# A change to a kernel

A Trainium2 kernel in Tile for eight cores. Each change is traced through the code before it is run; then its result is given, and at the end why.

## The inputs

From the reference program:

~~~python
D_MODEL = 1024
BATCH = 1
SEQ = 1024
DEPTH = 1
DEC_BATCH = 1
DEC_SEQ = 512
PAST_LEN = 128
ATTN_WIDTH = D_MODEL // 2
CONV_WIDTH = D_MODEL - ATTN_WIDTH
HEAD_DIM = 64
N_HEADS = ATTN_WIDTH // HEAD_DIM
N_KV_HEADS = 2
KV_GROUP = N_HEADS // N_KV_HEADS
KV_WIDTH = N_KV_HEADS * HEAD_DIM
IN_WIDTH = ATTN_WIDTH + 2 * KV_WIDTH + 2 * CONV_WIDTH
CONV_K = 31
GRID_W = 64
ROPE_THETA = 10000.0
AXIS_DIM = HEAD_DIM // 2
Q_BLOCK = 128
N_EXPERTS = 16
EXPERT_FF = 2 * D_MODEL
CAPACITY_FACTOR = 2
EPS = 1e-6
kernel_name = "hymba_attn_conformer_ec_moe_encoder"
_drawn_inputs = setup_float32
def setup_float32(seed: int = 0) -> dict:
    key = jax.random.key(0)
    ks = jax.random.split(key, 20)
    f32 = jnp.float32
    def nrm(k, shape, scale):
        return jax.random.normal(k, shape, f32) * scale
    def gain(k, shape):
        return 1.0 + 0.02 * jax.random.normal(k, shape, f32)
    return {
        "x_prompt": nrm(ks[0], (BATCH, SEQ, D_MODEL), 1.0),
        "x_sample": nrm(ks[1], (DEC_BATCH, DEC_SEQ, D_MODEL), 1.0),
        "attn_norm_g": gain(ks[2], (DEPTH, D_MODEL)),
        "w_in": nrm(ks[3], (DEPTH, D_MODEL, IN_WIDTH), D_MODEL ** -0.5),
        "q_norm_g": gain(ks[4], (DEPTH, HEAD_DIM)),
        "k_norm_g": gain(ks[5], (DEPTH, HEAD_DIM)),
        "conv_dw_w": nrm(ks[6], (DEPTH, CONV_K, CONV_WIDTH), CONV_K ** -0.5),
        "conv_dw_b": nrm(ks[7], (DEPTH, CONV_WIDTH), 0.02),
        "conv_ln_g": gain(ks[8], (DEPTH, CONV_WIDTH)),
        "conv_ln_b": nrm(ks[9], (DEPTH, CONV_WIDTH), 0.02),
        "attn_out_g": gain(ks[10], (DEPTH, ATTN_WIDTH)),
        "conv_out_g": gain(ks[11], (DEPTH, CONV_WIDTH)),
        "w_out": nrm(ks[12], (DEPTH, D_MODEL, D_MODEL), D_MODEL ** -0.5),
        "ffn_norm_g": gain(ks[13], (DEPTH, D_MODEL)),
        "w_router": nrm(ks[14], (DEPTH, D_MODEL, N_EXPERTS), D_MODEL ** -0.5),
        "w_gate": nrm(ks[15], (DEPTH, N_EXPERTS, D_MODEL, EXPERT_FF), D_MODEL ** -0.5),
        "w_up": nrm(ks[16], (DEPTH, N_EXPERTS, D_MODEL, EXPERT_FF), D_MODEL ** -0.5),
        "w_down": nrm(ks[17], (DEPTH, N_EXPERTS, EXPERT_FF, D_MODEL), EXPERT_FF ** -0.5),
    }
def setup_float32(seed=0):
    import zlib
    import numpy as np
    out = dict(_drawn_inputs(seed))
    spreads = {}
    factors = {'q_norm_g': 4.269,
     'k_norm_g': 3.853,
     'conv_ln_g': 4.043,
     'conv_ln_b': 4.695,
     'attn_out_g': 4.389,
     'conv_out_g': 4.23,
     'ffn_norm_g': 4.272}
    for name, (base, spread) in spreads.items():
        noise = np.random.default_rng([zlib.crc32(name.encode()), seed]).standard_normal(out[name].shape)
        drawn = base * np.exp(spread * noise) if base else spread * noise
        out[name] = __import__('jax').numpy.asarray(drawn.astype(out[name].dtype))
    for name, factor in factors.items():
        out[name] = (out[name] * factor).astype(out[name].dtype)
    return out
def setup_inputs():
    return {k: jnp.asarray(v).astype(jnp.bfloat16) for k, v in setup_float32(0).items()}
~~~

## The kernel

This version passes the check below. Parts that the changes do not touch are left out, as marked.

~~~python
import contextlib
import numpy as np
import concourse.bass as bass
import concourse.tile as tile
from concourse import mybir
F32 = mybir.dt.float32
BF = mybir.dt.bfloat16
FP = mybir.dt.float16
ACT = mybir.ActivationFunctionType
ALU = mybir.AluOpType
AX = mybir.AxisListType
ET = mybir.EngineType
GRP = [list(range(8))]
EPS = 1e-6
# ... lines 15 to 22 left out
def _rope_table():
    n = 1024
    row = np.repeat(np.arange(n // 64, dtype=np.float64), 64)
    col = np.tile(np.arange(64, dtype=np.float64), n // 64)
    inv = 10000.0 ** (-np.arange(0, 32, 2, dtype=np.float64) / 32)
    ang = np.concatenate([row[:, None] * inv, col[:, None] * inv], axis=-1)
# ... lines 29 to 66 left out
def kernel(tc, ins, outs):
    nc = tc.nc
    pe, dve, act, pool, sp = nc.tensor, nc.vector, nc.scalar, nc.gpsimd, nc.sync
    pid = sp.partition_id()
    xp, xs = ins["x_prompt"][0], ins["x_sample"][0]
# ... lines 72 to 76 left out
    with contextlib.ExitStack() as st:
        RG = st.enter_context(tc.tile_pool(name="RG", bufs=1))
# ... lines 79 to 81 left out
        ps = st.enter_context(tc.tile_pool(name="ps", bufs=8, space=bass.MemoryType.PSUM))
        dr = st.enter_context(tc.tile_pool(name="dr", bufs=1, space=bass.MemoryType.DRAM))
        st.enter_context(tc.manual_schedule(engines={ET.PE, ET.SP}))
        def R(shape, dt, name, kb):
            return RG.tile(shape, dt, name=name, offset=int(kb * KB))
        def T2(shape, dt, name):
            return f2.tile(shape, dt, name=name, tag="f2")
        def PS(shape, dt, name):
            return ps.tile(shape, dt, name=name, tag="b")
# ... lines 91 to 94 left out
        def rsq(out, ss, scale, eps, cols):
# ... lines 96 to 99 left out
            pool.tensor_scalar(tv, ss, scale, eps, op0=ALU.mult, op1=ALU.add)
            pool.tensor_tensor(out, tv, nhalf[p0:p0 + p, 0:cols], op=ALU.pow)
        x0 = R([128, 1024], BF, "x0", 100)
        xt1 = R([128, 1024], BF, "xt1", 102)
        xS2 = R([128, 1024], BF, "xS2", 104)
        win = ins["w_in"][0].rearrange("(k p) c -> p k c", p=128)
        sp.dma_start(out=x0[:], in_=xp[bass.ds(pid * 128, 128), :])
        c16 = cst.tile([128, 336], FP, name="c16")
        act.dma_start(out=c16[:], in_=c16_t[:, :])
        gx = cst.tile([128, 8], BF, name="gx")
        act.dma_start(out=gx[:], in_=ins["attn_norm_g"][0, :].rearrange("(k p) -> p k", p=128), allow_slow_non_contiguous=True)
        sp.dma_start(out=xt1[0:16, :], in_=xp[bass.ds((pid * 128 + 128) % 1024, 16), :])
        sp.dma_start(out=xt1[16:32, :], in_=xp[bass.ds((pid * 128 + 1008) % 1024, 16), :])
        sp.dma_start(out=xt1[32:48, :], in_=xs[bass.ds((pid * 64 + 496) % 512, 16), :])
        sp.dma_start(out=xt1[48:112, :], in_=xs[bass.ds(pid * 64, 64), :])
        sp.dma_start(out=xt1[112:128, :], in_=xs[bass.ds((pid * 64 + 64) % 512, 16), :])
        wkv = R([128, 8, 256], BF, "wkv", 24)
        sp.dma_start(out=wkv[:], in_=win[:, :, 512:768])
        pcs = cst.tile([128, 264], F32, name="pcs")
        sp.dma_start(out=pcs[:], in_=pc_t[bass.ds(pid, 1), :, :].rearrange("a p c -> (a p) c"))
        wcv = R([128, 8, 512], BF, "wcv", 36)
        wcg = R([128, 8, 512], BF, "wcg", 44)
        wq = R([128, 8, 512], BF, "wq", 28)
        sp.dma_start(out=wq[:], in_=win[:, :, 0:512])
        qkg = cst.tile([128, 2, 64], BF, name="qkg")
        sp.dma_start(out=qkg[:, 0, :], in_=ins["q_norm_g"][0, :].partition_broadcast(128))
        sp.dma_start(out=qkg[:, 1, :], in_=ins["k_norm_g"][0, :].partition_broadcast(128))
        c32 = cst.tile([128, 512], F32, name="c32")
        sp.dma_start(out=c32[:], in_=c32_t[:, :])
        dwr = R([32, 512], BF, "dwr", 148)
        pool.memset(dwr[:], 0.0)
        for h in range(2):
            sp.dma_start(out=wcv[:, :, h * 256:(h + 1) * 256], in_=win[:, :, 768 + h * 256:768 + (h + 1) * 256])
            sp.dma_start(out=wcg[:, :, h * 256:(h + 1) * 256], in_=win[:, :, 1280 + h * 256:1280 + (h + 1) * 256])
        sp.dma_start(out=dwr[0:31, :], in_=ins["conv_dw_w"][0])
        sp.dma_start(out=xS2[0:64, :], in_=xs[bass.ds(pid * 64, 64), :])
        sp.dma_start(out=xS2[64:128, :], in_=xs[bass.ds(pid * 64, 64), :])
        dwb = cst.tile([128, 4], BF, name="dwb")
        sp.dma_start(out=dwb[:], in_=ins["conv_dw_b"][0, :].rearrange("(c p) -> p c", p=128), allow_slow_non_contiguous=True)
        gb = R([128, 4, 512], BF, "gb", 154)
        for i, nm in enumerate(("attn_out_g", "conv_out_g", "conv_ln_g", "conv_ln_b")):
            sp.dma_start(out=gb[:, i, :], in_=ins[nm][0, :].partition_broadcast(128))
        gff = R([128, 1024], BF, "gff", 158)
        sp.dma_start(out=gff[:], in_=ins["ffn_norm_g"][0, :].partition_broadcast(128))
        wr = cst.tile([128, 8, 16], BF, name="wr")
        sp.dma_start(out=wr[:], in_=ins["w_router"][0].rearrange("(k p) e -> p k e", p=128))
        wo = R([128, 8, 1024], BF, "wo", 124)
        sp.dma_start(out=wo[:], in_=ins["w_out"][0].rearrange("(k p) c -> p k c", p=128))
        io = cst.tile([128, 1024], FP, name="io")
        sp.dma_start(out=io[:], in_=io_t[0:1, :].rearrange("a n -> (a n)").partition_broadcast(128))
# ... lines 150 to 160 left out
        def load_chunk(e, i):
            kind, c = ORDER[i]
            t = R([128, 4096], BF, f"w{kind}{e}{c}", 8 * i)
            if kind == "d":
                v = t[:].rearrange("p (k c) -> p k c", k=16)
                src = ins["w_down"][0, e].rearrange("(k p) c -> p k c", p=128)[:, :, c * 256:(c + 1) * 256]
            else:
                v = t[:].rearrange("p (k c) -> p k c", k=8)
                w = ins["w_gate"] if kind == "g" else ins["w_up"]
                src = w[0, e].rearrange("(k p) c -> p k c", p=128)[:, :, c * 512:(c + 1) * 512]
            sp.dma_start(out=v, in_=src)
            wch[(e, kind, c)] = v
        identb = cst.tile([128, 128], BF, name="identb")
# ... lines 174 to 179 left out
        pts = [PS([128, 4, 256], BF, "pt") for _ in range(2)]
# ... lines 181 to 189 left out
        def x_norm(i, xt):
            junk = T2([128, 1024], BF, "junk")
            act.activation(junk[:], xt[:], ACT.Square, accum_out=xn_ss[:, i:i + 1])
            pool.tensor_scalar(ms[:, i:i + 1], xn_ss[:, i:i + 1], 1.0 / 1024, EPS, op0=ALU.mult, op1=ALU.add)
            pool.tensor_tensor(xn_rs[:, i:i + 1], ms[:, i:i + 1], nhalf[:, 0:1], op=ALU.pow)
            if i != 1:
                dve.tensor_scalar(eq[:, 0, i:i + 1], ms[:, i:i + 1], 64 * EPS, None, op0=ALU.mult)
                dve.tensor_scalar(eq[:, 1, i:i + 1], ms[:, i:i + 1], EPS, None, op0=ALU.mult)
# ... lines 198 to 200 left out
        for s in range(2):
# ... lines 202 to 211 left out
            rt.append(t)
        def rope(src, rows, nh, j, s, out, rs):
            T = rows.stop - rows.start
# ... lines 215 to 222 left out
            s2 = r3.rearrange("p h (d two) -> p h d two", two=2)
            b2 = rt[s][rows, j, 1, :].rearrange("p (d two) -> p d two", two=2)
            for o, eng in ((0, pool if nh > 2 else dve), (1, dve)):
                eng.tensor_tensor(v2[:, :, :, o], s2[:, :, :, 1 - o],
                                  b2[:, :, o].unsqueeze(1).to_broadcast([T, nh, 32]), op=ALU.mult)
            dve.tensor_tensor(t1[rows], t1[rows], t2[rows], op=ALU.add)
            dve.tensor_tensor(out, t1[rows], rs.unsqueeze(2).to_broadcast([T, nh, 64]), op=ALU.mult)
        KA, KB_, VA, qA, qB = [None] * 2, [None] * 2, [None] * 2, [None] * 2, [None] * 2
# ... lines 231 to 235 left out
        VA[0] = R([128, 8, 2, 129], FP, "VA0", AT + 12)
        VA[1] = R([128, 4, 2, 129], FP, "VA1", AT + 16.25)
# ... lines 238 to 243 left out
        pkP = PS([128, 256], F32, "pk")
        n = 0
        for hl in range(2):
            for k in range(8):
                pe.matmul(pkP[:], lhsT=xT[:, k, hl, 0:128], rhs=wkv[:, k, :], start=n == 0, stop=n == 15)
# ... lines 249 to 252 left out
        pR = PS([128, 256], F32, "pR")
# ... lines 254 to 278 left out
        def k_transpose(s, kh, kl, T):
            pka = PS([128, 2, T], FP, "pka")
            pkb = PS([64, 2, T], FP, "pkb")
# ... lines 282 to 290 left out
        CW = ((0, 160, 128), (160, 96, 64))
        conv_pc = {}
        def conv_proj(s, c):
            lo, w, _ = CW[s]
            pc = PS([128, 2, 256], F32, "pc")
            for j, wt in enumerate((wcv, wcg)):
                n = 0
                for hl in range(2):
                    for k in range(8):
                        pe.matmul(pc[:, j, 0:w], lhsT=wt[:, k, c * 128:(c + 1) * 128], rhs=xT[:, k, hl, lo:lo + w],
# ... lines 301 to 304 left out
        ud = [dr.tile([512, 320], FP, name="ud0"), dr.tile([512, 192], FP, name="ud1")]
        USH = [R([128, 16, 316], FP, "USH0", 52), R([128, 16, 188], FP, "USH1", 52 + 10112 / 1024)]
        def glu(s, c, late=False):
            lo, w, _ = CW[s]
# ... lines 309 to 316 left out
            dve.scalar_tensor_tensor(u[:], th[:], 1.0, cr[:], op0=ALU.add, op1=ALU.mult)
# ... lines 318 to 322 left out
        def shift(s, c):
            sp.dma_start(out=ud[s][c * 128:(c + 1) * 128], in_=Uhl[s][:, c].rearrange("p a t -> p (a t)"))
            n = 2 * CW[s][1] - 4
            src = ud[s][c * 128:(c + 1) * 128].rearrange("(g c) x -> c g x", c=32)
            for j in range(4):
                sp.dma_start(out=USH[s][32 * j:32 * j + 32, 4 * c:4 * c + 4, :], in_=src[:, :, j + 1:j + 1 + n])
        khP, klP, vsP = k_side(0, pkP[:, 0:128], pkP[:, 128:256], slice(0, 128), 128, 0)
        pqP = PS([128, 512], F32, "pq")
        n = 0
        for hl in range(2):
            for k in range(8):
                pe.matmul(pqP[:], lhsT=xT[:, k, hl, 0:128], rhs=wq[:, k, :], start=n == 0, stop=n == 15)
# ... lines 335 to 337 left out
        with tc.collective(replica_groups=GRP, shared_outs=[KA[0][:], KB_[0][0:64], VA[0][:]], sems=2, stream="kp") as cc:
# ... lines 339 to 341 left out
            i3 = cc.remote_dma_broadcast_einops(VA[0][:].rearrange("p r h d -> p r (h d)"), vsP[:].rearrange("p h d -> p (h d)"),
                                                remote_sem=r2, repeat="R p f -> S p R f")
            cc.wait_inc(r1, i1 + i2, acquire=[KA[0][:], KB_[0][0:64]])
            cc.wait_inc(r2, i3, acquire=[VA[0][:]])
        def q_side(s, src, nh, rsi):
# ... lines 347 to 349 left out
            dve.tensor_reduce(ss[:, 0:nh], sq[:].rearrange("p (h d) -> p h d", d=64), axis=AX.X, op=ALU.add)
# ... lines 351 to 367 left out
        load_chunk(0, 0)
        conv_proj(0, 2)
        glu(0, 2)
        pdw = PS([128, 16, 8], F32, "pdw")
# ... lines 372 to 382 left out
        pqa = PS([128, 8, 128], FP, "pqa")
# ... lines 384 to 390 left out
        load_chunk(0, 1)
        load_chunk(0, 2)
        pkS = PS([128, 128], F32, "pk")
        n = 0
        for hl in range(2):
            for k in range(8):
                for v in range(2):
                    pe.matmul(pkS[64 * v:64 * v + 64, :], lhsT=xT[:, k, hl, 176:240], rhs=wkv[:, k, v * 128:(v + 1) * 128],
                              start=n == 0, stop=n == 15)
                n += 1
        pqS = PS([128, 256], F32, "pq")
        n = 0
        for hl in range(2):
            for k in range(8):
                for v in range(2):
                    pe.matmul(pqS[64 * v:64 * v + 64, :], lhsT=xT[:, k, hl, 176:240], rhs=wq[:, k, v * 256:(v + 1) * 256],
# ... lines 407 to 411 left out
        load_chunk(0, 3)
        Vd = dr.tile([512, 258], FP, name="Vd")
        def kq_s():
            kaS, kbS = k_transpose(1, khS, klS, 64)
            with tc.collective(replica_groups=GRP, shared_outs=[KA[1][:], KB_[1][0:64], Vd[:]], sems=2, stream="ks") as cc:
                r1, r2 = cc.sems
                i1 = cc.remote_dma_broadcast_einops(KA[1][:], kaS[:], remote_sem=r1, repeat="R p h t -> S p h R t")
                i2 = cc.remote_dma_broadcast_einops(KB_[1][0:64], kbS[:], remote_sem=r1, repeat="R p h t -> S p h R t")
                i3 = cc.remote_dma_broadcast_einops(Vd[:], vsS[64:128].rearrange("p h d -> p (h d)"),
# ... lines 421 to 427 stand in the diff
            dve.tensor_copy(qA[1][:], pqb[:].rearrange("p i g t -> p g i t"))
            act.copy(qB[1][0:64, 0], pqb[0:64, :, 0, :])
            act.copy(qB[1][0:64, 1], pqb[64:128, :, 1, :])
        Kf = [KA[s][:].rearrange("p h r t -> p h (r t)") for s in range(2)]
        Lf = [KB_[s][:].rearrange("p h r t -> p h (r t)") for s in range(2)]
        mx = cst.tile([128, 2, 8], F32, name="mx")
        dwbf = cst.tile([128, 4], F32, name="dwbf")
        dve.tensor_copy(dwbf[:], dwb[:])
        CV = [R([128, 4, 128], F32, "CV0", 120), R([128, 4, 64], F32, "CV1", 122)]
        def pass1(i):
            for b in range(2):
                for g in range(2):
                    h = g * 4 + i
                    pm = PS([128, 512], F32, "pm")
# ... lines 442 to 444 left out
        def conv(s, c):
            _, w, T = CW[s]
            po = PS([128, 128], F32, "po")
            n = 0
            for tg in range(8):
                for hl in range(2):
                    for gg in range(4):
                        g = 4 * c + gg
                        o = hl * w + 4 * tg
                        pe.matmul(po[32 * gg:32 * gg + 32, 0:T], lhsT=Wd[:, tg, g, :], rhs=USH[s][:, g, o:o + T],
                                  start=n == 0, stop=n == 15)
                    n += 1
            act.activation(CV[s][:, c, :], po[:, 0:T], ACT.Identity, bias=dwbf[:, c:c + 1], scale=0.5)
        for i in range(4):
            pass1(i)
# ... lines 460 to 465 stand in the diff
        PTs = R([128, 4, 2, 256], FP, "PTs", 116)
        nm = S([128, 8], "nm", FP)
        dve.tensor_tensor(nm[:], mx[:, 0], mx[:, 1], op=ALU.max)
        def max_rows(g):
            pn = PS([128, 128], FP, "pn")
            pe.transpose(pn[64:68, :], nm[:, g * 4:(g + 1) * 4], ident, tile_position=(0, 64))
            dve.tensor_tensor(qB[0][64:68, g * 4:(g + 1) * 4, :], pn[64:68, :].unsqueeze(1).to_broadcast([4, 4, 128]),
                              pcs[64:68, 1:5].unsqueeze(2).to_broadcast([4, 4, 128]), op=ALU.mult)
        def scores(g, r):
            p = PS([128, 512], F32, "pst")
            pe.matmul(p[:], lhsT=Kf[0][:, g, r * 128:(r + 1) * 128],
                      rhs=qA[0][:, g * 4:(g + 1) * 4, :].rearrange("p h t -> p (h t)"), start=True, stop=False)
            pe.matmul(p[:], lhsT=Lf[0][0:68, g, r * 128:(r + 1) * 128],
                      rhs=qB[0][0:68, g * 4:(g + 1) * 4, :].rearrange("p h t -> p (h t)"), start=False, stop=True)
            act.activation(PT[g][:, r, :], p[:], ACT.Exp)
        pov = [None, None]
        def pv(g, r):
            if r == 0:
                pov[g] = PS([128, 4, 65], F32, "pov")
            for h in range(4):
                for hl in range(2):
                    w = 65 if hl == 0 else 64
                    pe.matmul(pov[g][:, h, 0:w], lhsT=PT[g][:, r, h * 128:(h + 1) * 128],
                              rhs=VA[0][:, r, g, 65 * hl:65 * hl + w],
                              start=(r == 0 and h == 0 and hl == 0), stop=(r == 7 and h == 3 and hl == 1), skip_group_check=True)
        at = [T2([128, 512], F32, "at") for _ in range(2)]
        def att_out(g):
            rc = S([128, 4], "rc")
            dve.reciprocal(rc[:], pov[g][:, :, 64])
            dve.tensor_tensor(at[0][:, g * 256:(g + 1) * 256].rearrange("p (h d) -> p h d", d=64),
                              pov[g][:, :, 0:64], rc[:].unsqueeze(2).to_broadcast([128, 4, 64]), op=ALU.mult)
        mxs = cst.tile([128, 2, 2], FP, name="mxs")
        def pass1_s():
            for ip in range(2):
                for g in range(2):
                    pm = PS([128, 512], F32, "pm")
                    rows = slice(64 * g, 64 * g + 64)
                    pe.matmul(pm[:], lhsT=qA[1][rows, g, 2 * ip:2 * ip + 2, :].rearrange("p i t -> p (i t)"),
                              rhs=Kf[1][rows, g, :], start=True, stop=True)
                    dve.reduce_max(mxs[:, g, ip:ip + 1], pm[:], axis=AX.X)
        def max_rows_s(g):
            pn = PS([128, 128], FP, "pn")
            pe.transpose(pn[64:66, :], mxs[:, g, :], ident, tile_position=(0, 64))
            dve.tensor_tensor(qB[1][64:66, g].rearrange("p (a b) t -> p a (b t)", a=2), pn[64:66, :].unsqueeze(1).to_broadcast([2, 2, 128]),
                              pcs[64:66, 5:7].unsqueeze(2).to_broadcast([2, 2, 128]), op=ALU.mult)
        def scores_s(g, r):
            p = PS([128, 256], F32, "pst")
            pe.matmul(p[:], lhsT=Kf[1][:, g, r * 128:(r + 1) * 128], rhs=qA[1][:, g].rearrange("p i t -> p (i t)"),
                      start=True, stop=False)
            pe.matmul(p[:], lhsT=Lf[1][0:66, g, r * 128:(r + 1) * 128], rhs=qB[1][0:66, g].rearrange("p i t -> p (i t)"),
                      start=False, stop=True)
            act.activation(PTs[:, r, g, :], p[:], ACT.Exp)
        povs = [None, None]
        def pv_s(g):
            povs[g] = PS([128, 2, 65], F32, "pov")
            n = 0
            for r in range(4):
                for ip in range(2):
                    for hl in range(2):
                        w = 65 if hl == 0 else 64
                        pe.matmul(povs[g][:, ip, 0:w], lhsT=PTs[:, r, g, ip * 128:(ip + 1) * 128],
                                  rhs=VA[1][:, r, g, 65 * hl:65 * hl + w], start=n == 0, stop=n == 15, skip_group_check=True)
                        n += 1
            rc = S([128, 2], "rc")
            dve.reciprocal(rc[:], povs[g][:, :, 64])
            for i2 in range(2):
                rows = slice(64 * i2, 64 * i2 + 64)
                o = at[1][0:64, g * 256:(g + 1) * 256].rearrange("p (a b d) -> p a b d", a=2, b=2)[:, :, i2, :]
                dve.tensor_tensor(o, povs[g][rows, :, 0:64], rc[rows].unsqueeze(2).to_broadcast([64, 2, 64]), op=ALU.mult)
        def conv_post(s):
            T = 128 if s == 0 else 64
            pcv = PS([128, 512], F32, "pcv")
            for c in range(4):
                pe.transpose(pcv[:T, c * 128:(c + 1) * 128], CV[s][:, c, :], identf)
            st6 = S([128, 6], "st6")
            mv = S([128, 2], "mv")
            dve.bn_stats(st6[:T], pcv[:T])
            dve.bn_aggr(mv[:T], st6[:T])
            rl = S([128, 1], "rl")
            rsq(rl[:T], mv[:T, 1:2], 1.0, EPS, 1)
            z = T2([128, 512], F32, "z")
            dve.scalar_tensor_tensor(z[:T], pcv[:T], mv[:T, 0:1], gb[:T, 2, :], op0=ALU.subtract, op1=ALU.mult)
            dve.scalar_tensor_tensor(z[:T], z[:T], rl[:T], gb[:T, 3, :], op0=ALU.mult, op1=ALU.add)
            tz = T2([128, 512], F32, "tz")
            act.activation(tz[:T], z[:T], ACT.Tanh, scale=0.5)
            dve.scalar_tensor_tensor(z[:T], tz[:T], 1.0, z[:T], op0=ALU.add, op1=ALU.mult)
            return z
        def split_norm(s, v, gi, eps):
            T = 128 if s == 0 else 64
            ss = S([128, 1], "ss")
            junk = T2([128, 512], BF, "junk")
            act.activation(junk[:T], v[:T], ACT.Square, accum_out=ss[:T])
            rs = S([128, 1], "rs")
            rsq(rs[:T], ss[:T], 1.0 / 512, eps, 1)
            eng = dve if s == 0 else pool
            if s == 0:
                dve.scalar_tensor_tensor(v[:T], v[:T], rs[:T], gb[:T, gi, :], op0=ALU.mult, op1=ALU.mult)
            else:
                act.activation(v[:T], v[:T], ACT.Copy, scale=rs[:T])
                pool.tensor_tensor(v[:T], v[:T], gb[:T, gi, :], op=ALU.mult)
            o = T2([128, 2, 512], FP, "hl")
# ... lines 567 to 573 stand in the diff
            for hl in range(2):
# ... lines 575 to 624 stand in the diff
            for _ in range(n):
                next(g, None)
        def drain(g):
            for _ in g:
                pass
        rl, rsc = {}, {}
        SQ = ((1024, 128, 8), (512, 64, 4))
        def rank_load(e, s):
            n, cap, nt = SQ[s]
# ... lines 634 to 640 stand in the diff
                sp.dma_start(out=rsc[s][:, 0:nt], in_=rowd[s][2].rearrange("r t -> (r t)").rearrange("(j p) -> p j", p=128),
                             allow_slow_non_contiguous=True)
            return row, col
        def router(s):
            T = 128 if s == 0 else 64
            x1 = X1[s]
            W = 1024 if s == 0 else 512
            pf = T2([128, 512], F32, "pf")
            hh = [T2([128, 2, 512], FP, "hh") for _ in range(W // 512)]
            ss = S([128, 2], "ss2")
            hT = [T2([128, 8, T], FP, "hT") for _ in range(2)]
            nb = W // 512
            pfs = [pf] + [T2([128, 512], F32, "pf") for _ in range(nb - 1)]
            gv = []
            for b in range(nb):
# ... lines 656 to 661 left out
                act.copy(hh[b][:, 0], pfs[b][:])
                dve.tensor_tensor(hh[b][:, 1], pfs[b][:], hh[b][:, 0], op=ALU.subtract)
            junk = T2([128, 1024], BF, "junk")
            act.activation(junk[:, 0:W], x1[:], ACT.Square, accum_out=ss[:, 0:1])
            if s == 1:
                pp = PS([128, 1], F32, "pp")
# ... lines 668 to 670 left out
            rsq(rs[:], ss[:, (0 if s == 0 else 1):(1 if s == 0 else 2)], 1.0 / 1024, EPS, 1)
            for hl in range(2):
                ph = PS([128, 8, T], FP, "ph")
                if s == 0:
                    for k in range(8):
                        pe.transpose(ph[:, k, :], hh[k // 4][:, hl, (k % 4) * 128:(k % 4 + 1) * 128], ident)
                    (act.copy if hl == 0 else dve.tensor_copy)(hT[hl][:], ph[:])
                else:
                    for k in range(4):
                        pe.transpose(ph[:, 2 * k:2 * k + 2, :].rearrange("p a t -> p (a t)"), hh[0][:, hl, k * 128:(k + 1) * 128], ident)
                    (act.copy if hl == 0 else dve.tensor_copy)(
                        hT[hl][:].rearrange("p (a k) t -> p a k t", a=2), ph[:].rearrange("p (k a) t -> p a k t", a=2))
            yield
            with tc.collective(replica_groups=GRP, shared_outs=[hd[s][:]], sems=1, stream=f"h{s}") as cc:
                (r,) = cc.sems
                inc = 0
                for b in range(2):
                    src = hh[b][:, 0, :] if s == 0 else hh[0][64 * b:64 * b + 64, 0, :]
# ... lines 689 to 691 left out
            pl = PS([128, 16], F32, "pl")
            n = 0
            for hl in range(2):
                for k in range(8):
                    pe.matmul(pl[:T], lhsT=hT[hl][:, k, :], rhs=wr[:, k, :], start=n == 0, stop=n == 15)
# ... lines 697 to 710 left out
            paf = PS([24, T], F32, "paf")
            pe.transpose(paf[:], af[:T], identf[:T, :T])
            aT = S([24, 128], "aT")
            dve.tensor_copy(aT[:, 0:T], paf[:])
            with tc.collective(replica_groups=GRP, shared_outs=[rowd[s][:]], sems=1, stream=f"aff{s}") as cc:
                (r,) = cc.sems
                inc = cc.remote_dma_broadcast_einops(rowd[s][:], aT[:, 0:T], remote_sem=r, rearrange="R (S a) t -> S a R t")
                cc.wait_inc(r, inc, acquire=[rowd[s][:]])
            yield
# ... lines 720 to 740 stand in the diff
                    for k in range(4):
                        for v in range(2):
                            pe.matmul(pmS[64 * v:64 * v + 64, :], lhsT=mT[1][:, kk + hl * 4 + k, :],
                                      rhs=wo[:, wk + k, v * 512:(v + 1) * 512], start=n == 0, stop=n == 15)
                        n += 1
                yield
            for v in range(2):
                rows = slice(64 * v, 64 * v + 64)
                dve.tensor_tensor(X1[1][rows], pmS[rows], xrS[rows], op=ALU.add)
            yield from router(1)
        L = cst.tile([128, 6], F32, name="L")
        LA = cst.tile([128, 8, 6], F32, name="LA")
        xg = [[R([128, 8, 128], FP, "xgP0", 96), R([128, 8, 64], FP, "xgS0", 146)],
# ... lines 754 to 760 stand in the diff
            tg = S([128, 8, 3], "tg", FP)
            dve.tensor_copy(tg[:, 0:nt, 0], tokid[:, 0:nt])
            prk = PS([128, 8], F32, "prk")
            wins = S([128, 8], "wins")
            for i in range(nt):
                C = T2([128, n], FP, "C")
                dve.scalar_tensor_tensor(C[:, i * 128:(i + 1) * 128], row[:, i * 128:(i + 1) * 128], col[:, i:i + 1], tri,
                                         op0=ALU.subtract, op1=ALU.is_lt)
                if i < nt - 1:
                    dve.tensor_scalar(C[:, (i + 1) * 128:n], row[:, (i + 1) * 128:n], col[:, i:i + 1], None, op0=ALU.is_le)
# ... lines 771 to 778 left out
            dve.tensor_tensor(rk[:, 0:nt - 1], rk[:, 0:nt - 1], prk[:, 0:nt - 1], op=ALU.add)
# ... lines 780 to 786 left out
            pi = PS([128, 2, 3], F32, "pi")
# ... lines 788 to 802 left out
            pool.indirect_dma_start(out=xr[0:cap, :], out_offset=None, in_=hd[s][:],
                                    in_offset=bass.IndirectOffsetOnAxis(ap=ix[0:cap, 0:1], axis=0))
            xrs[e, s] = xr
            yield
            dve.tensor_scalar(xr[0:cap, :], xr[0:cap, :], rsl[0:cap], None, op0=ALU.mult)
            px = PS([128, 8, cap], FP, "px")
# ... lines 809 to 813 left out
        def gate_up(e, s, hook=lambda m: None):
            cap = SQ[s][1]
            per = 256 // cap
            for m0 in range(0, 16, per):
                pab = PS([128, 2, per, cap], F32, "pab")
                for i in range(per):
                    m = m0 + i
                    for j, kd in enumerate("gu"):
                        w = wch[(e, kd, m // 4)]
                        for k in range(8):
                            pe.matmul(pab[:, j, i, :], lhsT=w[:, k, (m % 4) * 128:(m % 4 + 1) * 128], rhs=xg[e][s][:, k, :],
                                      start=(j == 0 and i == 0 and k == 0), stop=(j == 1 and i == per - 1 and k == 7),
                                      skip_group_check=True)
                    hook(m)
                sl = S([128, per, cap], "sl")
# ... lines 829 to 835 stand in the diff
                py = PS([128, 512], F32, "py")
                for q in range(2):
                    for k in range(16):
                        pe.matmul(py[:, q * 256:(q + 1) * 256], lhsT=ac[0][:, k, :], rhs=wch[(e, "d", 2 * a + q)][:, k, :],
                                  start=(q == 0 and k == 0), stop=(q == 1 and k == 15), skip_group_check=True)
                    hook(2 * a + q)
                f = py[:].rearrange("p (s f) -> p s f", s=8)
# ... lines 843 to 849 left out
        def down_s(e):
            rs_ = Rs[64 * e:64 * e + 64]
            for a in range(2):
                Os = T2([64, 8, 64], BF, "Os")
                py = PS([128, 256], F32, "pys")
                for k in range(16):
                    for v in range(2):
                        pe.matmul(py[64 * v:64 * v + 64, :], lhsT=ac[1][:, k, :], rhs=wch[(e, "d", 2 * a + v)][:, k, :],
                                  start=k == 0, stop=k == 15)
                act.copy(Os[:, 0:4], py[0:64, :].rearrange("p (s f) -> p s f", s=4))
                dve.tensor_copy(Os[:, 4:8], py[64:128, :].rearrange("p (s f) -> p s f", s=4))
                with tc.collective(replica_groups=GRP, shared_outs=[rs_[:, a]], sems=1, stream="down") as cc:
# ... lines 862 to 898 stand in the diff
            (r,) = cc.sems
            inc = 0
            for a in range(2):
                inc += cc.remote_dma_broadcast_einops(XDp[:, :, a, :], X1[0][:, a * 512:(a + 1) * 512].rearrange("p (s f) -> p s f", s=8),
                                                      remote_sem=r, rearrange="R p S f -> S p R f")
# ... lines 904 to 915 stand in the diff
            (r,) = cc.sems
            inc = cc.remote_dma_broadcast_einops(LA[:], L[:], remote_sem=r, repeat="R p f -> S p R f")
            cc.wait_inc(r, inc, acquire=[LA[:]])
        Gp = [R([128, 8, 1024], FP, "Gp0", 100), R([128, 8, 1024], FP, "Gp1", 124)]
        Gs = R([128, 8, 512], FP, "Gs", 116)
        accP = [PS([128, 4, 2, 64], F32, f"acc{i}") for i in range(2)]
        accS = PS([128, 4, 2, 64], F32, "accS")
# ... lines 923 to 931 left out
        def combine_s(a):
            for t in range(4):
                for r in range(8):
                    pe.matmul(accS[:, t, a], lhsT=Gs[:, r, t * 128:(t + 1) * 128], rhs=Rs[:, a, r, :],
                              start=(a == 0 and t == 0 and r == 0), stop=(a == 1 and t == 3 and r == 7), skip_group_check=True)
        ya = [R([128, 8, 8, 64], BF, "ya0", 100), R([128, 8, 8, 64], BF, "ya1", 108)]
        yas = [R([128, 4, 8, 64], BF, "yas0", 0), R([128, 4, 8, 64], BF, "yas1", 4)]
        def out_p(a):
            yb = T2([128, 8, 64], BF, "yb")
            for b in range(2):
                dve.tensor_tensor(yb[:, 4 * b:4 * b + 4], accP[b][:, :, a, :], XDp[:, 4 * b:4 * b + 4, a, :], op=ALU.add)
# ... lines 943 to 946 left out
            sp.dma_start(out=outs[0][0].rearrange("(t p) c -> p t c", p=128)[:, :, a * 512:(a + 1) * 512],
                         in_=ya[a][:].rearrange("p t r f -> p t (r f)"))
        def out_s(a):
            ys = T2([128, 4, 64], BF, "ys")
            dve.tensor_tensor(ys[:], accS[:, :, a, :], xds[:, :, a, :], op=ALU.add)
# ... lines 952 to 955 left out
            sp.dma_start(out=outs[1][0].rearrange("(t p) c -> p t c", p=128)[:, :, a * 512:(a + 1) * 512],
                         in_=yas[a][:].rearrange("p t r f -> p t (r f)"))
        xds = T2([128, 4, 2, 64], F32, "xds")
        sp.dma_start(out=xds[:], in_=xd1[:].rearrange("(t p) v f -> p t v f", p=128))
# ... lines 960 to 964 left out
                gmat(Gs, 512, 4, m - 8)
        gate_up(1, 0, gm)
        combine_p(0, slice(0, 2))
        drain(down_p(1))
        combine_p(1, slice(0, 1))
        out_p(0)
        def half_b(m):
# ... lines 972 to 978 stand in the diff
            combine_s(a)
            out_s(a)
~~~

## The check

Each version is built for the chip and then run in the instruction-level simulator with its race detector on. The run must end, and the outputs must be finite and agree with the reference within bounds. A version can fail by a data race, a semaphore race, a deadlock, NaN or inf, wrong values, a read of memory that it has not written, or a refusal by the build. The simulator fills memory that was never written with NaN and refuses most reads of bytes that still belong to an earlier tile. Tile gives a tile its slot at its first write; tiles of one tag take their slots in the order in which the code first writes them, while other ready work may be reordered; a deadlock over slots is found when the kernel is built. The race detector takes semaphore waits and drains, with what follows from them, as order. Queue order serves between TensorE's matmuls and transposes, except in the row-tile case below; on another engine it does not order a compute instruction's write after an earlier compute instruction's read, whatever the distance. It also counts as data races, when nothing orders them, two engines on one PSUM bank and 32-partition quadrant, reads included; two matmuls from different row tiles of one tiling mode into one bank and quadrant; and two Pool instructions in which different Q7 cores both read or both write the same 16 partitions, the cores being counted from each operand's start partition. A wait on an engine's compute instruction covers its earlier compute instructions. Most reads of SBUF or PSUM bytes last written under another tensor's name are refused, padding included.

## Change 1, to the kernel above

~~~diff
--- before.py
+++ after.py
@@ -421,7 +421,6 @@
                                                     remote_sem=r2, repeat="R p f -> S (R p) f")
                 cc.wait_inc(r1, i1 + i2, acquire=[KA[1][:], KB_[1][0:64]])
                 cc.wait_inc(r2, i3, acquire=[Vd[:]])
-            sp.dma_start(out=VA[1][:].rearrange("p j h d -> p j (h d)"), in_=Vd[:].rearrange("(j p) f -> p j f", p=128))
             pqb = PS([128, 4, 2, 64], FP, "pqb")
             for h in range(4):
                 pe.transpose(pqb[:, h].rearrange("p g t -> p (g t)"), qhS[:, h].rearrange("p a d -> p (a d)"), ident)
@@ -460,6 +459,13 @@
             conv_proj(1, i)
             conv(0, i)
             glu(1, i)
+            if i == 1:
+                kq_s()
+        sp.dma_start(out=VA[1][:].rearrange("p j h d -> p j (h d)"), in_=Vd[:].rearrange("(j p) f -> p j f", p=128))
+        xrP = R([128, 1024], BF, "xrP", 82)
+        xrS = R([128, 512], BF, "xrS", 123)
+        for v in range(2):
+            sp.dma_start(out=xrS[64 * v:64 * v + 64, :], in_=xs[bass.ds(pid * 64, 64), v * 512:(v + 1) * 512])
         for i in range(4, 7):
             load_chunk(0, i)
         PT = [R([128, 8, 512], FP, f"PT{g}", 100 + 8 * g) for g in range(2)]
@@ -567,7 +573,7 @@
             act.copy(o[:T, 0], v[:T])
             eng.tensor_tensor(o[:T, 1], v[:T], o[:T, 0], op=ALU.subtract)
             return o
-        mT = [R([128, 16, 128], FP, "mT0", 76), R([128, 16, 64], FP, "mT1", 152)]
+        mT = [R([128, 16, 128], FP, "mT0", 96), R([128, 16, 64], FP, "mT1", 152)]
         def mix_T(s, o, j):
             T = 128 if s == 0 else 64
             pa = PS([128, 8, T], FP, "pa")
@@ -575,50 +581,6 @@
                 for k in range(4):
                     pe.transpose(pa[:, hl * 4 + k, :], o[:T, hl, k * 128:(k + 1) * 128], ident[:T, :T])
             (act.copy if j == 0 or s == 1 else dve.tensor_copy)(mT[s][:, 8 * j:8 * j + 8, :], pa[:])
-        cz = [conv_post(0), None]
-        kq_s()
-        max_rows(0)
-        for r in range(8):
-            scores(0, r)
-        max_rows(1)
-        co0 = split_norm(0, cz[0], 1, 4 * EPS)
-        for r in range(8):
-            scores(1, r)
-            pv(0, r)
-        att_out(0)
-        mix_T(0, co0, 1)
-        for r in range(8):
-            pv(1, r)
-        att_out(1)
-        ao0 = split_norm(0, at[0], 0, EPS)
-        pass1_s()
-        for c in range(4):
-            conv(1, c)
-        xrP = R([128, 1024], BF, "xrP", 82)
-        xrS = R([128, 512], BF, "xrS", 84)
-        sp.dma_start(out=xrP[:], in_=xp[bass.ds(pid * 128, 128), :])
-        for v in range(2):
-            sp.dma_start(out=xrS[64 * v:64 * v + 64, :], in_=xs[bass.ds(pid * 64, 64), v * 512:(v + 1) * 512])
-        X1 = [R([128, 1024], F32, "X1p", 112), R([128, 512], F32, "X1s", 152)]
-        pmP = [PS([128, 512], F32, "pmP") for _ in range(2)]
-        n = 0
-        for hh in range(2):
-            for hl in range(2):
-                for k in range(4):
-                    pe.matmul(pmP[hh][:], lhsT=mT[0][:, 8 + hl * 4 + k, :], rhs=wo[:, 4 + k, hh * 512:(hh + 1) * 512],
-                              start=(hl == 0 and k == 0), stop=False)
-        mix_T(0, ao0, 0)
-        for hh in range(2):
-            for hl in range(2):
-                for k in range(4):
-                    pe.matmul(pmP[hh][:], lhsT=mT[0][:, hl * 4 + k, :], rhs=wo[:, k, hh * 512:(hh + 1) * 512],
-                              start=False, stop=(hl == 1 and k == 3))
-            dve.tensor_tensor(X1[0][:, hh * 512:(hh + 1) * 512], pmP[hh][:], xrP[:, hh * 512:(hh + 1) * 512], op=ALU.add)
-        max_rows_s(0)
-        max_rows_s(1)
-        for g in range(2):
-            for r in range(4):
-                scores_s(g, r)
         rowd = [dr.tile([3, 8, 128], F32, name="rd0"), dr.tile([3, 8, 64], F32, name="rd1")]
         hd = [dr.tile([1024, 1024], FP, name="hd0"), dr.tile([512, 1024], FP, name="hd1")]
         def step(g, n=1):
@@ -634,7 +596,7 @@
             col = S([128, 8], "col")
             flat = rowd[s][e].rearrange("r t -> (r t)")
             sp.dma_start(out=col[:, 0:nt], in_=flat.rearrange("(j p) -> p j", p=128), allow_slow_non_contiguous=True)
-            row = R([128, n], F32, f"row{e}{s}", 100 + 4 * e if s == 0 else 108 + 2 * e)
+            row = R([128, n], F32, f"row{e}{s}", 100 + 4 * e if s == 0 else 116 + 2 * e)
             sp.dma_start(out=row[:], in_=flat.partition_broadcast(128))
             if e == 0:
                 rsc[s] = S([128, 8], "rsc")
@@ -720,21 +682,12 @@
             for e in range(2):
                 rl[e, s] = rank_load(e, s)
             yield
-        load_chunk(0, 7)
-        load_chunk(0, 8)
-        r0 = router(0)
-        next(r0)
-        pv_s(0)
-        pv_s(1)
-        next(r0)
-        cz[1] = conv_post(1)
-        next(r0)
         def sample_2():
+            co1 = split_norm(1, cz[1], 1, 4 * EPS)
             ao1 = split_norm(1, at[1], 0, EPS)
-            co1 = split_norm(1, cz[1], 1, 4 * EPS)
             pmS = PS([128, 512], F32, "pmS")
             n = 0
-            for o, kk, wk in ((ao1, 0, 0), (co1, 8, 4)):
+            for o, kk, wk in ((co1, 8, 4), (ao1, 0, 0)):
                 mix_T(1, o, kk // 8)
                 yield
                 for hl in range(2):
@@ -754,7 +707,7 @@
               [R([128, 8, 128], FP, "xgP1", 98), R([128, 8, 64], FP, "xgS1", 147)]]
         ac = [R([128, 16, 128], BF, "acP", 140), R([128, 16, 64], BF, "acS", 144)]
         xrs = {}
-        mk = dr.tile([128, 8], FP, name="mk")
+        mk = dr.tile([64, 8], FP, name="mk")
         def rank(e, s, rc):
             n, cap, nt = SQ[s]
             row, col = rc
@@ -829,7 +782,7 @@
                 act.activation(sl[:], pab[:, 0], ACT.Silu)
                 dve.tensor_tensor(ac[s][:, m0:m0 + per, :], sl[:], pab[:, 1], op=ALU.mult)
         Rp = [R([128, 2, 8, 64], BF, f"Rp{e}", 148 + 2 * e) for e in range(2)]
-        Rs = R([128, 2, 8, 64], BF, "Rs", 152)
+        Rs = R([128, 2, 8, 64], BF, "Rs", 158)
         def down_p(e, hook=lambda m: None):
             Op = T2([128, 2, 8, 64], BF, "Op")
             for a in range(2):
@@ -862,37 +815,92 @@
                     (r,) = cc.sems
                     inc = cc.remote_dma_broadcast_einops(rs_[:, a], Os[:], remote_sem=r, rearrange="R p S f -> S p R f")
                     cc.wait_inc(r, inc, acquire=[rs_[:, a]])
+        X1 = [R([128, 1024], F32, "X1p", 112), R([128, 512], F32, "X1s", 152)]
+        cz = [None, None]
+        max_rows(0)
+        for r in range(3):
+            scores(0, r)
+        pass1_s()
+        for r in range(3, 6):
+            scores(0, r)
+        max_rows_s(0)
+        max_rows_s(1)
+        for g in range(2):
+            for r in range(4):
+                scores_s(g, r)
+        for r in range(6, 8):
+            scores(0, r)
+        for c in range(4):
+            conv(1, c)
+        for i in range(7, 9):
+            load_chunk(0, i)
+        cz[1] = conv_post(1)
+        pv_s(0)
+        pv_s(1)
+        max_rows(1)
         s2 = sample_2()
+        for r in range(8):
+            scores(1, r)
+            pv(0, r)
+            if r in (1, 3, 5, 6):
+                step(s2)
+        load_chunk(0, 9)
+        att_out(0)
+        cz[0] = conv_post(0)
+        co0 = split_norm(0, cz[0], 1, 4 * EPS)
+        for r in range(8):
+            pv(1, r)
+        att_out(1)
+        ao0 = split_norm(0, at[0], 0, EPS)
         step(s2)
+        mix_T(0, co0, 1)
+        sp.dma_start(out=xrP[:], in_=xp[bass.ds(pid * 128, 128), :])
+        pmP = [PS([128, 512], F32, "pmP") for _ in range(2)]
+        n = 0
+        for hh in range(2):
+            for hl in range(2):
+                for k in range(4):
+                    pe.matmul(pmP[hh][:], lhsT=mT[0][:, 8 + hl * 4 + k, :], rhs=wo[:, 4 + k, hh * 512:(hh + 1) * 512],
+                              start=(hl == 0 and k == 0), stop=False)
+        step(s2)
+        mix_T(0, ao0, 0)
+        for hh in range(2):
+            for hl in range(2):
+                for k in range(4):
+                    pe.matmul(pmP[hh][:], lhsT=mT[0][:, hl * 4 + k, :], rhs=wo[:, k, hh * 512:(hh + 1) * 512],
+                              start=False, stop=(hl == 1 and k == 3))
+            dve.tensor_tensor(X1[0][:, hh * 512:(hh + 1) * 512], pmP[hh][:], xrP[:, hh * 512:(hh + 1) * 512], op=ALU.add)
+        r0 = router(0)
+        step(s2)
+        next(r0)
+        step(s2)
+        rank01 = rank(0, 1, rl[0, 1])
+        next(r0)
+        step(rank01, 4)
+        next(r0)
+        step(rank01, 2)
+        sp.dma_start(out=mk[:], in_=xrs[0, 1][0:64, 0:8])
+        for i in range(10, 12):
+            load_chunk(0, i)
+        step(rank01)
         drain(r0)
         rank00 = rank(0, 0, rl[0, 0])
+        gate_up(0, 1, lambda m: step(rank00) if m >= 8 else None)
+        step(rank00, 2)
+        down_s(0)
+        drain(rank00)
         r10 = rank(1, 0, rl[1, 0])
-        step(s2)
-        step(rank00, 8)
-        step(s2)
-        step(rank00, 2)
-        step(s2)
-        step(r10, 4)
-        drain(rank00)
-        sp.dma_start(out=mk[:], in_=xrs[0, 0][:, 0:8])
-        for i in range(9, 12):
-            load_chunk(0, i)
+        r11 = rank(1, 1, rl[1, 1])
         def bg(m):
             if m in (1, 2):
                 step(r10, 2)
-            if m in (3, 4, 6):
+            if m in (3, 4, 5, 6, 7, 9):
                 step(r10)
-            if m in (0, 3, 4, 8):
-                step(s2)
-            if m == 8:
-                rl01.append(rank(0, 1, rl[0, 1]))
-            if m > 8:
-                step(rl01[0])
-        rl01 = []
+            if m > 9:
+                step(r11)
         gate_up(0, 0, bg)
         drain(r10)
-        drain(s2)
-        drain(rl01[0])
+        drain(r11)
         XDp = R([128, 8, 2, 64], F32, "XDp", 154)
         xd1 = dr.tile([512, 2, 64], F32, name="xd1")
         with tc.collective(replica_groups=GRP, shared_outs=[XDp[:], xd1[:]], sems=1, stream="res") as cc:
@@ -904,12 +912,9 @@
                 inc += cc.remote_dma_broadcast_einops(xd1[:, a, :], X1[1][64 * a:64 * a + 64].rearrange("p (s f) -> p s f", s=8),
                                                       remote_sem=r, rearrange="R p S f -> S (R p) f")
             cc.wait_inc(r, inc, acquire=[XDp[:], xd1[:]])
-        r11 = rank(1, 1, rl[1, 1])
-        gate_up(0, 1, lambda m: step(r11, 1 if m % 2 and m < 13 else 0))
         for i in range(8):
             load_chunk(1, i)
         drain(down_p(0))
-        down_s(0)
         for i in range(8, 12):
             load_chunk(1, i)
         with tc.collective(replica_groups=GRP, shared_outs=[LA[:]], sems=1, stream="lists") as cc:
@@ -972,7 +977,6 @@
             if m == 7:
                 combine_p(1, slice(1, 2))
                 out_p(1)
-        drain(r11)
         gate_up(1, 1, half_b)
         down_s(1)
         for a in range(2):
~~~

### Trace

1. Hunks, in order.
 - The `VA[1]` DMA leaves `kq_s`.
 - `kq_s()` is called at `i == 1`. The `VA[1]` DMA, the `xrP`/`xrS` tiles and the xrS loads follow the loop; xrS moves from 84 to 123 KB.
 - mT0 moves from 76 to 96.
 - The straight-line block with prompt attention and the output projection is removed.
 - Rows of s=1 move from 108+2e to 116+2e.
 - The old router calls go, and `sample_2` takes co1 before ao1.
 - mk becomes [64, 8].
 - Rs moves from 152 to 158.
 - A new main schedule is written: `s2`, `r0`, `rank01`, `rank00`, `r10` and `r11` steps, chunk loads 7 to 11, `down_s(0)` early.
 - The old `gate_up(0, 1)`/`down_s(0)` and the late `drain(r11)` go.

2. `kq_s` at i=1. It reads khS, klS, vsS and qhS. No printed line between the loop and the old call defines any of these, so they exist already. Its pka, pkb and pqb come after `glu(1, 1)` has consumed its pc, so few banks are held. Are its wait lines lost? `cc.wait_inc(r2, i3, acquire=[Vd[:]])` stays, and the `VA[1]` DMA after the loop still reads Vd under its own name. Placing it after i=2 and 3 also keeps SP, whose order is manual, from waiting on the collective ahead of later conv shift transfers. `pv_s` reads `VA[1]` later. The addresses of qA and qB are left out.

3. xrS at 123. Bytes: 512*2 = 1 KiB, so 123 to 124. CV1 is 4*64*4 = 1 KiB at 122 to 123, and wo starts at 124. No printed tile overlaps until Gs (116 to 124), long after `X1[1]` is formed. The `v` loop fills rows 0 to 63 and 64 to 127, so all 128 partitions are written before the add.

4. mT0 at 96 to 100 (16*128*2 = 4 KiB). xgP0 is 96 to 98 and xgP1 98 to 100. mT0's last read is the second pmP loop. xgP0 is written by rank00, created after `drain(r0)`; xgP1 by r10, later. No mT0 read follows an xg write. The move is needed since chunk 9 covers 72 to 80.

5. Chunk loads against the K, V and USH regions. USH1 runs from 61.875 to 67.75; chunks 7 and 8 cover 56 to 72 and are issued after `conv(1, c)` for c=0..3, its last reader. Could chunk 8 cover K bytes that `scores(1, r)` still reads? The value of `AT` is left out. The earlier version gives bounds: it wrote mT0 at 76 to 80 before `scores_s` and xrS at 84 to 85 before `pv_s`, so neither region held K1 or VA1. With VA0 at AT+12 and VA1 at AT+16.25, AT=68 would put VA1 on 84.25, which is excluded. For larger AT the K0 tiles must lie above K1 or at 72 and up. K1's readers, `pass1_s` and `scores_s`, precede chunk 8. The printed lines give no clash, though the q tiles are unseen. Chunk 9 follows `scores(1, 7)`. Chunks 10 and 11 (80 to 96) follow the X1 add that reads xrP at 82 to 84, as well as all pv calls.

6. PT and rows. PT0 100 to 108, PT1 108 to 116, PTs 116 to 120. `pv_s` reads PTs before any `rank_load(e, 1)`, whose rows now use 116 to 118 and 118 to 120. At the old 108 they would sit beside the newly concurrent PT1 life. Rows of s=0 (100 to 108) load in r0, after `pv(0, 7)`. X1p (112 to 116) is written after all `pv(1, r)`. Gs reuses 116 only after `drain(r11)`.

7. `sample_2` order. First pair (co1, 8, 4): mix_T writes `mT[1][:, 8:16]`, matmuls read 8+hl*4+k, wo rows 4+k. Second pair (ao1, 0, 0) writes 0:8. n goes 0 to 7, then 8 to 15: start at n=0 and stop at 15 on both v, whose outputs use different quadrants. By the Trainium skill's PSUM page `first_mm` clears a bank only on the quadrants written, so the v=1 start does not clear v=0's bits. cz[1] and at[1] are set before the first step.

8. Steps of s2. Yields 1 to 4 come from the two pairs. Steps at r=1, 3, 5, 6 take those four; then one after ao0, one after the first pmP loop, one after `r0 = router(0)`, one after `next(r0)`: 8 in all. Is `rl[0, 1]` present at `rank(0, 1, rl[0, 1])`? In the passing version it is used in `bg` at m=8 after 4+4 = 8 steps. rank_load stands just before the last yield, so the last yield is at most the 8th and the 8th step has run rank_load. The missing `drain(s2)` costs nothing.

9. Steps of r0: three `next`, then drain, the same count as before, so no StopIteration. `rl[0, 0]` is read after the drain.

10. Steps of the ranks. Is `xrs[0, 1]` set when `mk` reads it after 4+2 steps, and is rank01 complete with 7? The loop's yield is in left-out lines. The schedule fits one yield per i plus three more: s=1 gives 4+3 yields, the second of the three after the gather, and the seventh step reaches the last. The same model gives s=0 eleven yields: rank00 takes 8+2 then drain, r10 takes 4+6 then drain, r11 takes six (m=10..15) then drain. The earlier r10 had 4+4+3 = 11 steps, also a full run. This is inference; r11's and r10's drains are explicit, rank01's is not. `mk` [64, 8] matches the 64 rows of xr.

11. Rs at 158 to 160, over gff. gff belongs to the routers, both finished before `down_s(0)`. X1s keeps 152 to 154 until the "res" collective, which now follows `down_s(0)`; leaving Rs at 152 would have lost X1s, and the move closes that. XDp ends at 158. `acquire=[rs_[:, a]]` remains, and the "down" stream keeps the same order on every core.

12. Does a wait cycle arise? SP order is chunk 9, xrP, rank_load s=1, mk, chunks 10 and 11, with s=0 rank loads by the drain. mk waits for rank01's gather, which needs only PE work already ahead of it. `down_s(0)` needs down chunks, ahead of it on SP. PSUM: pov, pmS and two pmP are the long holders, under 8. f2's slot count is left out; at router(1)'s first yield co0, ao0, hh and two hT must be held together, five slots. Router(0) already holds two hh and two hT with at[1] in the older order, also five.

13. Legality: apart from `mk`, the new operands only move addresses; the xrS and `VA[1]` DMAs keep their shapes. The two `pmP` accumulation groups use whole tiles of their own.

14. Weighing: no certain fault was found. The riskiest access is `gate_up(0, 1)` reading xgS0 after rank01's uncounted completion; `step(rank01)` as the seventh step closes it under the consistent yield count. Remaining doubt is unseen addresses of q tiles and f2 slot count. The forecast is a pass.

Verdict before the run: it passes the check (chance of passing: 80 in 100).

### Result

The version passed the check.

## Why change 1 passed

A near version deadlocked:

~~~text
concourse.bass_interp.DeadlockException: Deadlock detected!
Tile Rs_1361 (needed by I-2799, InstRemoteDMABroadcastHostgenTriggerAnt from kernel.py::814) is waiting for a slot of tag 'offset=155648 bytes=2048 bufs=1 align_bytes=32' of pool 'RG' (bufs=1); all of that tag's slots are held by X1s_1363.
Tile mT0_1344 (needed by I-2110, InstTensorCopy from kernel.py::583) is waiting for a slot of tag 'offset=77824 bytes=4096 bufs=1 align_bytes=32' of pool 'RG' (bufs=1); live tiles on the bytes of that tag's free slots: wd01_1955.
If the tiles on a line above must be live at the same time, raise bufs= for their tag or give some of them another tag.
[cut]
~~~

From that version to this one:

~~~diff
--- before.py
+++ after.py
@@ -574,5 +574,5 @@
             eng.tensor_tensor(o[:T, 1], v[:T], o[:T, 0], op=ALU.subtract)
             return o
-        mT = [R([128, 16, 128], FP, "mT0", 76), R([128, 16, 64], FP, "mT1", 152)]
+        mT = [R([128, 16, 128], FP, "mT0", 96), R([128, 16, 64], FP, "mT1", 152)]
         def mix_T(s, o, j):
             T = 128 if s == 0 else 64
@@ -783,5 +783,5 @@
                 dve.tensor_tensor(ac[s][:, m0:m0 + per, :], sl[:], pab[:, 1], op=ALU.mult)
         Rp = [R([128, 2, 8, 64], BF, f"Rp{e}", 148 + 2 * e) for e in range(2)]
-        Rs = R([128, 2, 8, 64], BF, "Rs", 152)
+        Rs = R([128, 2, 8, 64], BF, "Rs", 158)
         def down_p(e, hook=lambda m: None):
             Op = T2([128, 2, 8, 64], BF, "Op")
~~~

It could most easily have broken on address reuse in pool `RG`, where a tile placed at an offset must wait until the tile on those bytes is released. The change moves `down_s(0)` ahead of the "res" collective that still reads `X1[1]`, and loads chunk 9 before `mix_T(0, co0, 1)` writes `mT[0]`. Two moved offsets keep this right.

`"Rs", 158` covers 158 to 160, the bytes of `gff` (2 KiB), whose readers stand in left-out lines; the pass shows that `Rs` gets the slot after them. `"mT0", 96` covers 96 to 100, shared, among the printed offsets, only with `xgP0` and `xgP1`, which are written after the last `pmP` matmul.

The near version differs in these two lines alone and its message names both. Tag offset=155648 is 152 KiB: `Rs`, needed by the opening of the collective in `down_s(0)`, waits for `X1s`, still to be read by the later "res" sends. Offset=77824 is 76 KiB: `mT0`, needed by `mix_T`'s copy, waits for `wd01`, chunk 9 at 72 to 80, issued earlier and held until `down_s(0)` and `down_p(0)` read it. The second wait closes a cycle: PE, whose order is manual, has the `pmP` matmuls that read `mT0` ahead of the matmuls that would release `wd01`. Whether the first wait alone would stop the build is not shown, since the "res" sends also read `X1[0]`, which the second wait holds up. The message says only that the slots are held and the tiles live; Tile releases a tile after all its accesses.

On a chip. No chip run of this version is shown, and a pass in the simulator leaves that open.

The trace in hindsight. Steps 4 and 11 decided it: they name chunk 9 over 72 to 80 and "leaving Rs at 152 would have lost X1s", the two places the near run hit. The near run shows a build deadlock there, not a lost tile, so step 11's "lost" is false in its effect: `Rs` waits for a slot that `X1s` holds.

Step 12 states "PSUM: pov, pmS and two pmP are the long holders"; pv(0, r) and pv(1, r) give two pov tiles, though not both need live together. Step 6's "newly concurrent PT1 life" is false: `router(1)`, which holds `rank_load(e, 1)`, starts only at the fifth `step(s2)`, after the last `pv(1, r)`, the last reader of PT1. Step 5 rested on the left-out `AT`, and its bound from xrS is not strict, since that load could also have waited for `VA1`. Step 10 rested on left-out yields and step 12 on the f2 count. The pass settles that this build finds slots for all tiles and that `rank01` is far enough along for its reads.

To carry over. When phases of a kernel with fixed-offset tiles are reordered, list for tiles on overlapping bytes the old holder's last access and the new tile's first writer in the new order, and check that the first comes earlier or at least does not depend on the second, by data or by a manual engine order.
